# A change to a kernel

A Trainium2 kernel in Tile. Each change is traced through the code before it is run; then its result is given, and at the end why.

## The inputs

From the reference program:

~~~python
D_MODEL = 1024
BATCH = 1
SEQ = 256
DEPTH = 2
HEAD_DIM = 64
ROPE_THETA = 10000.0
LN_EPS = 1e-5
A_HEADS = 8
IDX_HEADS = 8
IDX_DIM = 32
DSA_TOPK = 256
DSA_Q_BLOCK = 128
B_HEADS = 8
MOBA_BLOCK = 256
MOBA_TOPK = 3
MOBA_Q_CHUNK = 32
C_HEADS = 16
DILATED_CFG = ((128, 1), (512, 4), (2048, 16))
BAND_BLOCK = 128
D_FF = 2816
N_EXPERTS = 8
TOP_K = 2
D_FF_EXPERT = 3584
MOE_BLOCK = 256
DEEPNORM_ALPHA = (2 * DEPTH) ** 0.25
DEEPNORM_BETA = (8 * DEPTH) ** -0.25
N_EVEN = (DEPTH + 1) // 2
N_ODD = DEPTH // 2
EVEN_SPLITS = (A_HEADS * HEAD_DIM, HEAD_DIM, HEAD_DIM, IDX_HEADS * IDX_DIM, IDX_DIM, IDX_HEADS,
               B_HEADS * HEAD_DIM, B_HEADS * HEAD_DIM, B_HEADS * HEAD_DIM)
EVEN_IN = sum(EVEN_SPLITS)
EVEN_MIX = (A_HEADS + B_HEADS) * HEAD_DIM
ODD_MIX = C_HEADS * HEAD_DIM
ODD_IN = 3 * ODD_MIX
kernel_name = 'hybrid_dsa_moba_dilated_deepnorm_moe'
F32 = jnp.float32
_drawn_inputs = setup_inputs
def setup_inputs(seed: int = 0) -> dict:
    key = jax.random.key(seed)
    ks = jax.random.split(key, 20)
    def nrm(k, shape, scale):
        return jax.random.normal(k, shape, F32) * scale
    beta = DEEPNORM_BETA
    hd = HEAD_DIM
    even_col = jnp.concatenate([
        jnp.ones((A_HEADS * hd + hd,), F32), jnp.full((hd,), beta, F32),
        jnp.ones((IDX_HEADS * IDX_DIM + IDX_DIM + IDX_HEADS + 2 * B_HEADS * hd,), F32),
        jnp.full((B_HEADS * hd,), beta, F32)])
    odd_col = jnp.concatenate([jnp.ones((2 * ODD_MIX,), F32), jnp.full((ODD_MIX,), beta, F32)])
    d = D_MODEL
    return {
        'x': nrm(ks[0], (BATCH, SEQ, d), 1.0),
        'even_w_in': nrm(ks[1], (N_EVEN, d, EVEN_IN), d ** -0.5) * even_col,
        'even_w_out': nrm(ks[2], (N_EVEN, EVEN_MIX, d), EVEN_MIX ** -0.5 * beta),
        'even_ln1_g': 1.0 + nrm(ks[3], (N_EVEN, d), 0.02),
        'even_ln1_b': nrm(ks[4], (N_EVEN, d), 0.02),
        'even_w1': nrm(ks[5], (N_EVEN, d, D_FF), d ** -0.5),
        'even_w3': nrm(ks[6], (N_EVEN, d, D_FF), d ** -0.5),
        'even_w2': nrm(ks[7], (N_EVEN, D_FF, d), D_FF ** -0.5 * beta),
        'even_ln2_g': 1.0 + nrm(ks[8], (N_EVEN, d), 0.02),
        'even_ln2_b': nrm(ks[9], (N_EVEN, d), 0.02),
        'odd_w_in': nrm(ks[10], (N_ODD, d, ODD_IN), d ** -0.5) * odd_col,
        'odd_w_out': nrm(ks[11], (N_ODD, ODD_MIX, d), ODD_MIX ** -0.5 * beta),
        'odd_ln1_g': 1.0 + nrm(ks[12], (N_ODD, d), 0.02),
        'odd_ln1_b': nrm(ks[13], (N_ODD, d), 0.02),
        'odd_router': nrm(ks[14], (N_ODD, d, N_EXPERTS), d ** -0.5),
        'odd_w1': nrm(ks[15], (N_ODD, N_EXPERTS, d, D_FF_EXPERT), d ** -0.5),
        'odd_w3': nrm(ks[16], (N_ODD, N_EXPERTS, d, D_FF_EXPERT), d ** -0.5),
        'odd_w2': nrm(ks[17], (N_ODD, N_EXPERTS, D_FF_EXPERT, d), D_FF_EXPERT ** -0.5 * beta),
        'odd_ln2_g': 1.0 + nrm(ks[18], (N_ODD, d), 0.02),
        'odd_ln2_b': nrm(ks[19], (N_ODD, d), 0.02),
    }
def setup_inputs(seed=0):
    import zlib
    import numpy as np
    out = dict(_drawn_inputs(seed))
    spreads = {}
    factors = {}
    for name, (base, spread) in spreads.items():
        noise = np.random.default_rng([zlib.crc32(name.encode()), seed]).standard_normal(out[name].shape)
        drawn = base * np.exp(spread * noise) if base else spread * noise
        out[name] = __import__('jax').numpy.asarray(drawn.astype(out[name].dtype))
    for name, factor in factors.items():
        out[name] = (out[name] * factor).astype(out[name].dtype)
    return out
~~~

## The kernel

This version passes the check below. Parts that the changes do not touch are left out, as marked.

~~~python
from contextlib import ExitStack, nullcontext
import concourse.bass as bass
import concourse.tile as tile
from concourse import mybir
from concourse._compat import with_exitstack
F32 = mybir.dt.float32
F32R = mybir.dt.float32r
BF16 = mybir.dt.bfloat16
U32 = mybir.dt.uint32
I32 = mybir.dt.int32
AF = mybir.ActivationFunctionType
ALU = mybir.AluOpType
AX = mybir.AxisListType.X
PSUM = bass.MemoryType.PSUM
P = 128
D = 1024
T = 256
KT = D // P
HD = 64
NEG = -1e30
LN_EPS = 1e-5
DEPTH = 2
ALPHA = (2 * DEPTH) ** 0.25
D_FF = 2816
N_EXP = 8
D_FFE = 3584
DSA_K = 64
Q_A, K_A, V_A, I_Q, I_K, I_W, Q_B, K_B, V_B, E_IN = 0, 512, 576, 640, 896, 928, 936, 1448, 1960, 2472
C_ID, C_ZERO, C_TRI, C_D0, C_D1 = 0, 128, 256, 384, 512
C_C64, C_S64, C_C32, C_S32 = 768, 896, 1024, 1088
C_IOTA, C_PW, C_I8, C_UP, C_N = 1152, 1280, 1288, 1296, 1424
def constants():
    import numpy as np
    c = np.zeros((P, C_N), np.float32)
    p = np.arange(P)
    c[:, C_ID:C_ID + P] = np.eye(P)
    i, j = np.arange(T)[:, None], np.arange(T)[None, :]
    causal = j <= i
    neg = np.float32(NEG)
    c[:, C_TRI:C_TRI + P] = np.where(causal, np.float32(0), neg)[:P, :P]
    n = (causal & (i - j <= 128)).astype(np.int64)
    n += causal & ((i - j) % 4 == 0)
    n += causal & ((i - j) % 16 == 0)
    m = np.where(n > 0, np.float32(HD ** 0.5) * np.log(np.maximum(n, 1)).astype(np.float32), neg).astype(np.float32)
    c[:, C_D0:C_D0 + P] = m[:P, :P]
    c[:, C_D1:C_D1 + T] = m[P:, :]
    for dim, cc, cs in ((64, C_C64, C_S64), (32, C_C32, C_S32)):
        inv = np.float32(10000.0) ** (-np.arange(0, dim, 2, dtype=np.float32) / np.float32(dim))
        ang = np.arange(T, dtype=np.float32)[:, None] * inv[None, :]
        co, si = np.cos(ang), np.sin(ang)
        for h in range(2):
            s = slice(h * P, h * P + P)
            c[:, cc + h * dim:cc + (h + 1) * dim] = np.concatenate([co[s], co[s]], 1)
            c[:, cs + h * dim:cs + (h + 1) * dim] = np.concatenate([-si[s], si[s]], 1)
    c[:, C_IOTA:C_IOTA + P] = np.arange(1, P + 1)
    c[:, C_UP:C_UP + P] = (p[:, None] < p[None, :])
    c[:, C_PW] = -0.5
    c[:, C_PW + 1] = LN_EPS
    c[:, C_I8:C_I8 + 8] = np.arange(8)
    return c
def cols(n, m=4):
    return [(c, min(512, n - c), m) for c in range(0, n, 512)]
GRIDS = {
# ... lines 64 to 68 left out
ROWS = {n: {"even_w2": D_FF, "odd_w2": D_FFE}.get(n, D) for n in GRIDS}
def tiled(name, w):
    import numpy as np
    out = []
    for one in w:
        for c, n, m in GRIDS[name]:
            out.append(one[:, c:c + n].reshape(-1, m, P, n).transpose(0, 2, 1, 3).reshape(-1))
    return np.concatenate(out)
class Tiles:
    def __init__(self, name, ap, rows, base=0):
        self.grid, self.ap, self.rows, self.base = GRIDS[name], ap, rows, base
    def __getitem__(self, e):
        t = object.__new__(Tiles)
        t.grid, t.ap, t.rows = self.grid, self.ap, self.rows
        t.base = self.base + e * self.rows * sum(n for _, n, _ in self.grid)
        return t
    def at(self, r0, nr, c0, ncol):
        off = self.base
        for c, n, m in self.grid:
            if c <= c0 < c + n:
                break
            off += self.rows * n
        off += (r0 // m) * P * m * n + (r0 % m) * n + c0 - c
        if ncol == n:
            ap = [[m * n, P], [1, nr * n]]
        else:
            ap = [[m * n, P], [n, nr], [1, ncol]]
        return bass.AP(tensor=self.ap.tensor, offset=self.ap.offset + off, ap=ap)
@with_exitstack
def trunk(ctx: ExitStack, tc: tile.TileContext, a, out, R=6, WB=5, NF=16):
    nc = tc.nc
    V, A, G, TE = nc.vector, nc.scalar, nc.gpsimd, nc.tensor
    W = {n: Tiles(n, a[n], rows) for n, rows in ROWS.items()}
    cp = ctx.enter_context(tc.tile_pool(name="cp", bufs=1))
    rawp = ctx.enter_context(tc.tile_pool(name="rawp", bufs=1))
    wp = ctx.enter_context(tc.tile_pool(name="wp", bufs=WB))
    xp = ctx.enter_context(tc.tile_pool(name="xp", bufs=1))
    gbp = ctx.enter_context(tc.tile_pool(name="gbp", bufs=2))
    fp = ctx.enter_context(tc.tile_pool(name="fp", bufs=1))
    sm = ctx.enter_context(tc.tile_pool(name="sm", bufs=4))
    acc_p = ctx.enter_context(tc.tile_pool(name="acc_p", bufs=4, space=PSUM))
    wk_p = ctx.enter_context(tc.tile_pool(name="wk_p", bufs=4, space=PSUM))
    uid, late = [0], []
    def nm(s):
        uid[0] += 1
        return f"{s}_{uid[0]}"
    def bank(pool, tag):
        return pool.tile([P, 512], F32, tag=tag, name=nm(tag))
    fa = lambda s: fp.tile([P, 512], F32, tag="f", name=nm(s), bufs=NF)
    fb = lambda s: fp.tile([P, 512], F32R, tag="f", name=nm(s), bufs=NF)
    def big(s, dt=F32):
        return rawp.tile([P, 2048], dt, tag=s, name=nm(s), bufs=1).rearrange("p (k t) -> p k t", k=KT)
    acc = lambda: bank(acc_p, "acc")
    wk = lambda: bank(wk_p, "wk")
    cst = cp.tile([P, C_UP], F32, name="cst")
    x0 = xp.tile([P, 2, D], F32, tag="x", name="x0", bufs=2)
    upb = cp.tile([P, 2 * P], BF16, name="upb")
    V.memset(upb, 1.0)
    nc.sync.dma_start(cst[:, :P], a["const"][:, :P])
    def load_x(h):
        nc.sync.dma_start(x0[:, h, :], a["x"][0, h * P:(h + 1) * P, :])
    def warm(ps, n):
        for _ in range(n):
            TE.matmul(ps[:, :2 * P], lhsT=upb[:, P:], rhs=upb, start=True, stop=True)
    load_x(0)
    ident = cst[:, C_ID:C_ID + P]
    def raw():
        slot = "raw"
        if late:
            slot = late.pop(0)
            if slot == "x":
                return xp.tile([P, 2 * D], F32, tag="x", name=nm("raw"), bufs=2)
            late.append(slot)
        return rawp.tile([P, 2048], F32, tag=slot, name=nm("raw"), bufs=R if slot == "raw" else 1)
    def load(w, r0, nr, c0, ncol):
        t = raw()
        v = t[:, :nr * ncol].rearrange("p (k f) -> p k f", k=nr)
        src = w.at(r0, nr, c0, ncol)
        nc.sync.dma_start(v if len(src.shape) == 3 else t[:, :nr * ncol], src)
        return v
    def parts(v, hi, lo, by):
        A.activation(hi, v, AF.Copy)
        by.tensor_sub(lo, v, hi.bitcast(F32))
        return hi, lo
    def split(v, by=V):
        _, k, n = v.shape
        t = [wp.tile([P, 1024], F32R, tag=q, name=nm(q)) for q in ("hi", "lo")]
        return parts(v, *(q[:, :k * n].rearrange("p (k f) -> p k f", k=k) for q in t), by)
    def mm3(o, sh, sl, wh, wl, first, last):
        TE.matmul(o, lhsT=sh, rhs=wh, start=first, stop=False)
        TE.matmul(o, lhsT=sh, rhs=wl, start=False, stop=False)
        TE.matmul(o, lhsT=sl, rhs=wh, start=False, stop=last)
    def pieces(w, c0, ncol, n, m=4):
        for r in range(0, KT, m):
            v = load(w, r, m, c0, ncol)
            for q in range(0, m, n):
                yield (r + q, *split(v[:, q:q + n, :]))
    def ahead(w, c0, ncol, r=0):
        v = load(w, r, 4, c0, ncol)
        if r == 0:
            return [(q, *parts(v[:, q:q + 1, :], *(fb(x).rearrange("p (k f) -> p k f", k=1)[:, :, :ncol] for x in ("hi", "lo")), G))
                    for q in range(4)]
        return [(r + q, *split(v[:, q:q + 2, :], G)) for q in (0, 2)]
    def products(o, s, k, wh, wl, late=False):
        n = wh.shape[2]
        if late:
            for j in range(wh.shape[1]):
                for q in range(2):
                    TE.matmul(o[:, :n], lhsT=s(k + j)[q], rhs=wh[:, j, :], start=k + j + q == 0, stop=False)
            for j in range(wh.shape[1]):
                TE.matmul(o[:, :n], lhsT=s(k + j)[0], rhs=wl[:, j, :], start=False, stop=k + j == KT - 1)
            return
        for j in range(wh.shape[1]):
            sh, sl = s(k + j)
            mm3(o[:, :n], sh, sl, wh[:, j, :], wl[:, j, :], k + j == 0, k + j == KT - 1)
    def up(outs, w, c0, ncol, sta, ws=None, between=None):
        if ws is None:
            for q in pieces(w, c0, ncol, 2):
                for o, s in zip(outs, sta):
                    products(o, s, *q)
                yield
        else:
            for i in range(len(sta)):
                for q in ws:
                    products(outs[i], sta[i], *q)
                if i == 0 and between:
                    between()
    def run(*gens):
        for g in gens:
            yield from g
    def step(g, n=1):
        for _ in range(n):
            next(g, None)
    def end(g):
        for _ in g:
            pass
    def bcast(w, q=nc.gpsimd):
        t = gbp.tile([P, D], F32, tag="gb", name=nm("gb"))
        q.dma_start(t, bass.AP(tensor=w.tensor, offset=w.offset, ap=[[0, P], [1, D]]))
        return t
    def to_T(x, h, th, tl):
        for g in range(0, KT, 4):
            ps = wk()
            for j in range(4):
                TE.transpose(ps[:, j * P:(j + 1) * P], x[:, (g + j) * P:(g + j + 1) * P], ident)
            pv = ps.rearrange("p (k t) -> p k t", k=4)
            oh = th[h][:, g:g + 4, :]
            A.activation(oh, pv, AF.Copy)
            V.tensor_sub(tl[h][:, g:g + 4, :], pv, oh.bitcast(F32))
    def layer_norm(xin, f, gt, bt, xo):
        st = sm.tile([P, 2, 6], F32, tag="st", name=nm("st"), bufs=2)
        z = [xo[:, d * 512:d * 512 + 512] for d in range(2)]
        for d in range(2):
            V.scalar_tensor_tensor(z[d], xin[:, d * 512:d * 512 + 512], ALPHA, f[d], op0=ALU.mult, op1=ALU.add)
            V.bn_stats(st[:, d, :], z[d])
        return norm(z, st, gt, bt, xo)
    def norm(z, st, gt, bt, xo):
        mv = sm.tile([P, 2], F32, tag="mv", name=nm("mv"))
        V.bn_aggr(mv, st.rearrange("p a b -> p (a b)"))
        ve = sm.tile([P, 1], F32, tag="ve", name=nm("ve"))
        V.tensor_scalar(ve, mv[:, 1:2], LN_EPS, None, op0=ALU.add)
        rs = sm.tile([P, 1], F32, tag="rs", name=nm("rs"))
# ... lines 231 to 237 left out
        return i.ins, pw.ins
    def rope(dst, ps, h, nh, dim, cc, cs):
        hf = dim // 2
        co = cst[:, cc + h * dim:cc + (h + 1) * dim].unsqueeze(1).broadcast_to([P, nh, dim])
        s0 = cst[:, cs + h * dim:cs + h * dim + hf].unsqueeze(1).broadcast_to([P, nh, hf])
        s1 = cst[:, cs + h * dim + hf:cs + (h + 1) * dim].unsqueeze(1).broadcast_to([P, nh, hf])
        t = fa("rt")[:, :nh * dim].rearrange("p (n d) -> p n d", n=nh)
        V.tensor_mul(t[:, :, :hf], ps[:, :, hf:], s0)
        V.tensor_mul(t[:, :, hf:], ps[:, :, :hf], s1)
        V.tensor_mul(dst, ps, co)
        V.tensor_add(dst, dst, t)
    def blocks_T(src, nb, dst, b0, h):
        ps = wk()
        for j in range(nb):
            TE.transpose(ps[:, j * P:(j + 1) * P], src[:, j * P:(j + 1) * P], ident)
        A.activation(dst[:, b0:b0 + nb, h * P:(h + 1) * P],
                     ps[:, :nb * P].rearrange("p (k t) -> p k t", k=nb), AF.Copy)
    def heads(hs, oh, ol, more=0):
        def scores(two):
            ss = [wk(), wk()]
            for f, t, n in ((0, P, P), (P, T, T)):
                for s, (pair, e, qT, kT, vs, m0, m1) in zip(ss, two):
                    r = slice(e * HD, (e + 1) * HD)
                    TE.matmul(s[:, f:f + n], lhsT=qT[r, f:t], rhs=kT[r, :n], start=True, stop=True)
            return ss
        def probs(hd, s):
            pair, e, qT, kT, vs, m0, m1 = hd
            sb = fa("sb")[:, :P + T]
            mx = sm.tile([P, 2], F32, tag="mx", name=nm("mx"))
# ... lines 267 to 271 left out
            su = sm.tile([P, 2], F32, tag="su", name=nm("su"))
            A.activation(sb[:, :P], sb[:, :P], AF.Exp, bias=mx[:, 0:1], scale=-1.0, accum_out=su[:, 0:1])
            A.activation(sb[:, P:], sb[:, P:], AF.Exp, bias=mx[:, 1:2], scale=-1.0, accum_out=su[:, 1:2])
            rc = sm.tile([P, 2], F32, tag="rc", name=nm("rc"))
# ... lines 276 to 279 left out
        def turned(e, s, sb):
            for j in range(3):
                TE.transpose(s[:, j * P:(j + 1) * P], sb[:, j * P:(j + 1) * P], ident)
            pb = fa("pb")[:, :P + T]
            (A.copy if e == 0 else V.tensor_copy)(pb, s[:, :P + T])
            return pb
        def values(two, ss, pbs):
            pair = two[0][0]
            for h, js in ((1, (0, 1)), (0, (0,))):
                for j in js:
                    for e, (hd, pb) in enumerate(zip(two, pbs)):
                        TE.matmul(ss[h][e * HD:(e + 1) * HD, 3 * P:], lhsT=hd[4][j], rhs=pb[:, (h + j) * P:(h + j + 1) * P],
                                  start=j == 0, stop=j == js[-1])
                o, c = ss[h][:, 3 * P:], slice(h * P, (h + 1) * P)
                A.activation(oh[:, pair, c], o, AF.Copy)
                V.tensor_sub(ol[:, pair, c], o, oh[:, pair, c].bitcast(F32))
        pairs = [hs[i:i + 2] for i in range(0, len(hs), 2)]
        begun = []
        def begin():
            if pairs:
                two = pairs.pop(0)
                ss = scores(two)
                begun.append((two, ss, [probs(hd, s) for hd, s in zip(two, ss)]))
        for _ in range(1 + more):
            begin()
        while begun:
# ... lines 306 to 316 left out
            else:
                yield
    def out_proj(w, oh, ol, accs, groups):
        n = 0
        for g in groups:
# ... lines 322 to 334 left out
    def new_xT():
        return [[xp.tile([P, KT, P], F32R, tag=f"xT{q}{h}", name=nm("xT")) for h in range(2)] for q in range(2)]
    def halves(th, tl):
        return [lambda k, h=h: (th[h][:, k, :], tl[h][:, k, :]) for h in range(2)]
    w_in = W["even_w_in"][0]
    xTh, xTl = new_xT()
    sta = halves(xTh, xTl)
    ps = [acc(), acc()]
# ... lines 343 to 364 left out
    iw = sm.tile([P, 2, 8], F32, tag="iw", name="iw", bufs=1)
# ... lines 366 to 382 left out
    rt = cp.tile([P, KT, N_EXP], F32, name="rt")
    up_f = fa("up")[:, :P]
    nc.sync.dma_start(up_f, a["const"][:, C_UP:])
    V.tensor_copy(upb[:, :P], up_f)
    def proj_heads(w, c0, dst, b0, ws=None, between=None):
        ps = [acc(), acc()]
        yield from up(ps, w, c0, 512, sta, ws, between)
        for h in range(2):
            q = fa("qr").rearrange("p (n d) -> p n d", n=8)
            rope(q, ps[h].rearrange("p (n d) -> p n d", n=8), h, 8, HD, C_C64, C_S64)
            blocks_T(q.rearrange("p n d -> p (n d)"), 4, dst, b0, h)
    def proj_v(w, c0, dst, o0):
        ps = [acc(), acc()]
        yield from up(ps, w, c0, 512, sta)
        for h in range(2):
            A.activation(dst[:, h, o0:o0 + 512], ps[h], AF.Copy)
    tri0 = cst[:, C_TRI:C_TRI + P]
    def index(h):
# ... lines 401 to 417 left out
        for i in range(DSA_K // 8):
            m8 = sm.tile([P, 8], F32, tag="m8", name=nm("m8"))
# ... lines 420 to 425 left out
    def weave(main, filler, n=1):
        for _ in main:
            step(filler, n)
    def weave2(main, filler, limit):
        n = 0
        for i, _ in enumerate(main):
            if i % 3 == 2 and n < limit:
                step(filler)
                n += 1
# ... lines 435 to 437 left out
    def head_list(pairs, qT, kT, vv, m0, m1):
        return [(i, e, qT[:, i, :], kT[:, i, :], [vv[:, h, i * P + e * HD:i * P + (e + 1) * HD] for h in range(2)],
                 m0, m1) for i in pairs for e in range(2)]
# ... lines 441 to 451 left out
    w1, w3, w2 = W["even_w1"][0], W["even_w3"][0], W["even_w2"][0]
# ... lines 453 to 459 left out
    accs = [[acc(), acc()] for h in range(2)]
    op = out_proj(W["even_w_out"][0], oh, ol, accs, [(4, 5), (6, 7), (0, 1, 2, 3)])
    ws = ahead(w1, *chunks[0])
# ... lines 463 to 465 left out
    def finish_ln(accs, xin, gt, bt):
        xo = xp.tile([P, 2, D], F32, tag="x", name=nm("x"), bufs=2)
        th, tl = new_xT()
        layer_norm(xin[:, 0, :], accs[0], gt, bt, xo[:, 0, :])
        to_T(xo[:, 0, :], 0, th, tl)
        i = layer_norm(xin[:, 1, :], accs[1], gt, bt, xo[:, 1, :])
        return xo, halves(th, tl), lambda: to_T(xo[:, 1, :], 1, th, tl), i
    x1, sta, rest, (behind, _) = finish_ln(accs, x0, g1, b1)
    def swiglu(items, ws, between=None, behind=None, next_ws=None, tail=False):
        def gate_T(it, g):
            n = it[4]
            gs = []
            for q in g:
                pt = wk()
                for j in range(n // P):
                    TE.transpose(pt[:, j * P:(j + 1) * P], q[:, j * P:(j + 1) * P], ident)
                gh, gl = fb("gh"), fb("gl")
                A.activation(gh[:, :n], pt[:, :n], AF.Copy)
                V.tensor_sub(gl[:, :n], pt[:, :n], gh[:, :n].bitcast(F32))
                gs.append((gh, gl))
            return gs
        def down(it, gs, fill=iter(())):
            w1, w3, w2, c0, n, sta, accs, first, last, pre, post = it
            nr = n // P
            accs = accs()
            for r in range(0, nr, 2) if not last else [0]:
                ws = []
                m = 1 if tail and it is items[-1] else 2
                for q in range(r, nr if last else r + 2, m):
                    v = load(w2, c0 // P + q, m, 0, D)
                    ws += [split(v[:, j:j + 1, :]) for j in range(m)]
                for i, (gh, gl) in enumerate(gs):
                    for d in range(2):
                        for j, (wh, wl) in enumerate(ws):
                            s = slice((r + j) * P, (r + j + 1) * P)
                            c = slice(d * 512, (d + 1) * 512)
                            mm3(accs[i][d], gh[:, s], gl[:, s], wh[:, 0, c], wl[:, 0, c],
                                first and r + j == 0, last and r + j == nr - 1)
                            step(fill)
            end(fill)
            if post:
                post()
        prev = after = None
        for it in items:
# ... lines 510 to 513 left out
            if fill:
# ... lines 515 to 518 left out
                else:
                    end(fill)
            sta = sta()
            p1 = [wk() for _ in sta]
            u = up(p1, w1, c0, n, sta, ws, between)
            step(u, 2)
            if prev:
                gs = gate_T(*prev)
            end(u)
            s = [fa("sl") for _ in sta]
# ... lines 529 to 531 left out
            if prev and not held:
                down(prev[0], gs)
            p3 = [wk() for _ in sta]
            with tc.issue_after(behind) if ws else nullcontext():
                end(up(p3, w3, c0, n, sta))
            ws = None
            if held:
                down(prev[0], gs)
            for q, p in zip(s, p3):
                V.tensor_mul(q[:, :n], q[:, :n], p[:, :n])
# ... lines 542 to 545 left out
    accs = [[acc(), acc()] for h in range(2)]
    odd_in = W["odd_w_in"][0]
    ws = swiglu([(w1, w3, w2, c0, n, lambda: sta, lambda: accs, i == 0, i == len(chunks) - 1, None, None)
            for i, (c0, n) in enumerate(chunks)], ws, rest, behind, lambda r=0: ahead(odd_in, 0, 512, r))
    x2, sta, rest, (behind, _) = finish_ln(accs, x1, g2, b2)
# ... lines 551 to 556 left out
    ol = big("ol", F32R)
    def proj(g, ws=None, between=None):
        return run(proj_heads(w_in, g * 512, qT, 4 * g, ws, between), proj_heads(w_in, D + g * 512, kT, 4 * g),
                   proj_v(w_in, 2 * D + g * 512, vv, g * 512))
# ... lines 561 to 563 left out
    p1 = proj(1)
    weave(dil(range(4), 0), p1)
    end(p1)
    accs = [[acc(), acc()] for h in range(2)]
    op = out_proj(W["odd_w_out"][0], oh, ol, accs, [(0, 1), (2, 3), (4, 5, 6, 7)])
    w1, w3, w2 = (W[q] for q in ("odd_w1", "odd_w3", "odd_w2"))
    ws = ahead(w1[0], 0, 512)
# ... lines 571 to 574 left out
    x3 = xp.tile([P, 2, D], F32, tag="x", name="x3", bufs=2)
# ... lines 576 to 578 left out
    mask, slot, top = [], [], []
    pw2 = wk()
    io8 = cst[:, C_I8:C_I8 + 8]
    xh, xl = ([t.rearrange("p k t -> p (k t)") for t in q] for q in new_xT())
    for h in range(2):
# ... lines 584 to 595 left out
        with tc.issue_after(behind):
            ls = sm.tile([P, 8], F32, tag="ls", name=nm("ls"), bufs=2)
            V.tensor_copy(ls, lg[:, :8])
            m8 = sm.tile([P, 8], F32, tag="m8", name=nm("m8"))
            i8 = sm.tile([P, 8], U32, tag="i8", name=nm("i8"), bufs=2)
            V.max(m8, ls)
            V.max_index(i8, m8, ls)
            fi = sm.tile([P, 8], F32, tag="fi", name=nm("fi"), bufs=2)
            V.tensor_copy(fi, i8)
            mb = [cp.tile([P, 8], BF16, name=nm("mb")) for _ in range(2)]
# ... lines 606 to 612 left out
    for h in range(2):
        pc = acc()
# ... lines 615 to 620 left out
        mk = sm.tile([P, 8], F32, tag="mk", name=nm("mk"), bufs=2)
        V.tensor_add(mk, mask[h][0], mask[h][1])
        s = cp.tile([P, 8], F32, name=nm("slot"))
        behind = V.scalar_tensor_tensor(s, pc[:, :8], 1.0, mk, op0=ALU.add, op1=ALU.mult).ins
        slot.append(s)
    pc = acc()
    mms = [m for q in mask for m in q]
    for i, m in enumerate(mms):
        TE.matmul(pc[:, :8], lhsT=upb[:, P:], rhs=m, start=i == 0, stop=i == len(mms) - 1)
    count = cp.tile([P, 8], F32, name="count")
    most = cp.tile([1, 1], I32, name="most")
    mx = sm.tile([1, 1], F32, tag="gs", name="mx")
    gg = []
    with tc.issue_after(behind):
        V.tensor_copy(count, pc[:, :8])
        V.tensor_reduce(mx, count[0:1, :], axis=AX, op=ALU.max)
        V.tensor_copy(most, mx)
        for h in range(2):
            m8 = top[h]
            d = sm.tile([P, 4], F32, tag="d", name=nm("d"), bufs=2)
            V.tensor_sub(d[:, 0:1], m8[:, 1:2], m8[:, 0:1])
            A.activation(d[:, 1:2], d[:, 0:1], AF.Exp)
            V.tensor_scalar(d[:, 2:3], d[:, 1:2], 1.0, None, op0=ALU.add)
            V.reciprocal(d[:, 3:4], d[:, 2:3])
            V.tensor_mul(d[:, 2:3], d[:, 1:2], d[:, 3:4])
            gt = cp.tile([P, 8], F32, name=nm("gt"))
            V.tensor_scalar(gt, mask[h][0], d[:, 3:4], None, op0=ALU.mult)
            V.scalar_tensor_tensor(gt, mask[h][1], d[:, 2:3], gt, op0=ALU.mult, op1=ALU.add)
            t = cp.tile([P, 8, 2], F32R, name=nm("gg"))
            A.activation(t[:, :, 0], gt, AF.Copy)
            V.tensor_sub(t[:, :, 1], gt, t[:, :, 0].bitcast(F32))
            gg.append(t)
    zacc = [[acc(), acc()] for h in range(2)]
    def residual():
        identr = fb("identr")[:, :P]
        A.activation(identr, ident, AF.Copy)
        for h in range(2):
            for d in range(2):
                v = x3[:, h, d * 512:(d + 1) * 512]
                hi, lo = fb("xa"), fb("xb")
                A.activation(hi, v, AF.Copy, scale=ALPHA)
                V.scalar_tensor_tensor(lo, v, ALPHA, hi.bitcast(F32), op0=ALU.mult, op1=ALU.subtract)
                TE.matmul(zacc[h][d], lhsT=identr, rhs=hi, start=True, stop=False)
                TE.matmul(zacc[h][d], lhsT=identr, rhs=lo, start=False, stop=False)
    iota = cst[:, C_IOTA:C_IOTA + P]
    state = {}
    new_y = lambda: xp.tile([P, 2, D], F32R, tag="x", name=nm("y"), bufs=2)
    def overflow():
        ws = [raw() for _ in range(2)]
        fs = [fa("more") for _ in range(4)] + [fb("more") for _ in range(2)]
        ys, m = new_y(), fs[3]
        with tc.If(nc.values_load(most, min_val=0, max_val=T) > P):
            over, nth, n = [m[:, 8 * i:8 * i + 8] for i in range(3)]
            V.tensor_scalar(over, count, P + 0.5, None, op0=ALU.is_gt)
            V.tensor_copy(n[:, 0:1], over[:, 0:1])
            for i in range(1, N_EXP):
                V.tensor_add(n[:, i:i + 1], n[:, i - 1:i], over[:, i:i + 1])
            V.tensor_mul(nth, n, over)
            for r in range(3):
                more(r, nth, m[:, 32:64], *ws, *fs, ys)
    def more(r, nth, m, wa, xg, wd0, wd1, g, _, fo, fg, ys):
        wd = wd0, wd1
        g = g[:, :P]
        one, t, col = [m[:, 8 * i:8 * i + 8] for i in range(3)]
        V.tensor_scalar(one, nth, float(r + 1), None, op0=ALU.is_equal)
        def pick(dst, src):
            V.tensor_mul(t, src, one)
            V.tensor_reduce(dst, t, axis=AX, op=ALU.add)
        ei = sm.tile([1, 1], I32, tag="ei", name=nm("ei"), bufs=1)
        pick(col[:, 2:3], io8)
        V.tensor_copy(ei, col[0:1, 2:3])
        e = nc.values_load(ei, min_val=0, max_val=N_EXP - 1)
        oneh = fo[:, :T].rearrange("p (h s) -> p h s", h=2)
        gate = [fg[:, 2 * h:2 * h + 2] for h in range(2)]
        for h in range(2):
            pick(col[:, h:h + 1], slot[h])
            V.tensor_scalar(col[:, h:h + 1], col[:, h:h + 1], float(-P), None, op0=ALU.add)
            V.tensor_scalar(oneh[:, h, :], iota, col[:, h:h + 1], None, op0=ALU.is_equal)
            for i in range(2):
                pick(col[:, 3 + i:4 + i], gg[h][:, :, i].bitcast(F32))
            V.tensor_copy(gate[h], col[:, 3:5])
        for k in range(KT):
            ps = wk()
            for i, xs in enumerate((xh[0], xh[1], xl[0], xl[1])):
                TE.matmul(ps[:, :P], lhsT=xs[:, k * P:(k + 1) * P], rhs=oneh[:, i % 2, :], start=i == 0, stop=i == 3)
            V.tensor_copy(xg[:, k * P:(k + 1) * P], ps[:, :P])
        y = xg[:, D:]
        V.memset(y, 0.0)
        v1, v3 = (a[q].rearrange("e (c r p k f) -> e c r p k f", c=D_FFE // 512, r=2, p=P, k=4)
                  for q in ("odd_w1", "odd_w3"))
        v2 = a["odd_w2"].rearrange("e (c r p k d) -> e c r p k d", c=D_FFE // 512, r=2, p=P, k=2)
        with tc.For_i(0, D_FFE // 512, 1) as c:
            for q in range(4):
                more_block(e, c, q, v1, v3, v2, wa, wd, xg, y, g)
        add_up([y[:, :512], y[:, 512:]], *by_slot(oneh, gate, fo[:, T:]), ys)
    def more_block(e, c, q, v1, v3, v2, wa, wd, xg, y, g):
            for j, w in enumerate((v1, v3)):
                for r in range(2):
                    nc.gpsimd.dma_start(
                        wa[:, j * D + r * 512:j * D + (r + 1) * 512].rearrange("p (k f) -> p k f", k=4),
                        w[bass.ds(e, 1), bass.ds(c, 1), r, :, :, q * P:(q + 1) * P].rearrange("e c p k f -> p (e c k) f"))
            for d in range(2):
                nc.gpsimd.dma_start(wd[d], v2[bass.ds(e, 1), bass.ds(c, 1), q // 2, :, q % 2, d * 512:d * 512 + 512].rearrange(
                    "e c p d -> p (e c d)"))
            ps = wk()
            for j in range(2):
                for k in range(KT):
                    TE.matmul(ps[:, j * P:(j + 1) * P], lhsT=wa[:, j * D + k * P:j * D + (k + 1) * P],
                              rhs=xg[:, k * P:(k + 1) * P], start=k == 0, stop=k == KT - 1)
            A.activation(g, ps[:, :P], AF.Silu)
            V.tensor_mul(g, g, ps[:, P:T])
            for d in range(2):
                c = slice(d * 512, (d + 1) * 512)
                ps = wk()
                TE.matmul(ps, lhsT=g, rhs=wd[d], start=True, stop=True)
                V.tensor_add(y[:, c], y[:, c], ps)
    def gather(e):
        oneh = fb("oneh").rearrange("p (h j s) -> p h j s", h=2, j=2)
        for h in range(2):
            for j in range(2):
                V.tensor_scalar(oneh[:, h, j, :], iota, slot[h][:, e + j:e + j + 1], None, op0=ALU.is_equal)
        xg = []
        for k in range(KT):
            ps = wk()
            for i, xs in enumerate((xh, xl)):
                for h in range(2):
                    TE.matmul(ps[:, i * T:(i + 1) * T], lhsT=xs[h][:, k * P:(k + 1) * P],
                              rhs=oneh[:, h].rearrange("p j s -> p (j s)"), start=h == 0, stop=h == 1)
            t = fb("xg")
            yield
            (A.copy if k % 2 else V.tensor_copy)(t, ps)
            xg.append(t.rearrange("p (a s) -> p a s", a=2))
        state["xg"], state["oneh"] = xg, oneh
    def begin(e):
        if e % 2 == 0:
            yield from gather(e)
        j = e % 2
        ssl = slice(j * P, (j + 1) * P)
        xg, oneh = state["xg"], state["oneh"]
        state["sta", e] = [lambda k: (xg[k][:, 0, ssl], xg[k][:, 1, ssl])]
        state["ot", e] = by_slot(oneh[:, :, j, :], [g[:, e, :] for g in gg], fb("ot")[:, :T])
    def by_slot(oneh, gate, ot):
        gs = sm.tile([P, 1], F32, tag="gs", name=nm("gs"))
        ps = wk()
        for h in range(2):
            TE.transpose(ps[:, h * P:(h + 1) * P], oneh[:, h, :].bitcast(F32), ident)
        for h in range(2):
            TE.matmul(ps[:, T:T + 2], lhsT=oneh[:, h, :], rhs=gate[h], start=h == 0, stop=h == 1)
        A.activation(ot, ps[:, :T], AF.Copy)
        V.tensor_copy(gs, ps[:, T:T + 1])
        V.tensor_add(gs, gs, ps[:, T + 1:T + 2])
        return ot, gs
    def e_acc(e):
        if ("acc", e) not in state:
            state["acc", e] = [[wk(), wk()]]
        return state["acc", e]
    def add_up(ys, ot, gs, y, last=False):
        for d in range(2):
            c = slice(d * 512, (d + 1) * 512)
            p = ys[d]
            yh, yl = y[:, 0, c], y[:, 1, c]
            A.activation(yh, p, AF.Copy, scale=gs)
            V.scalar_tensor_tensor(yl, p, gs, yh.bitcast(F32), op0=ALU.mult, op1=ALU.subtract)
            for h in range(2):
                s = slice(h * P, (h + 1) * P)
                TE.matmul(zacc[h][d], lhsT=ot[:, s], rhs=yh, start=False, stop=False)
                TE.matmul(zacc[h][d], lhsT=ot[:, s], rhs=yl, start=False, stop=last)
    def combine(e):
        add_up(state["acc", e][0], *state["ot", e], new_y(), e == N_EXP - 1)
    items = []
    for e in range(N_EXP):
        ch = [(c, 512) for c in range(0, D_FFE, 512)]
        if e == N_EXP - 1:
            ch[-1:] = [(D_FFE - 512, 256), (D_FFE - 256, 256)]
        for i, (c, n) in enumerate(ch):
            first, last = i == 0, i == len(ch) - 1
            pre = (lambda e=e: begin(e) if e % 2 == 0 else end(begin(e))) if first else residual if e == 0 and i == 2 else overflow if (e, i) == (5, 1) else None
            items.append((w1[e], w3[e], w2[e], c, n, lambda e=e: state["sta", e], lambda e=e: e_acc(e), first, last,
                          pre, (lambda e=e: combine(e)) if last else None))
    swiglu(items, ws, behind=behind, tail=True)
    xo = xp.tile([P, 2, D], F32, tag="x", name="xo", bufs=2)
    stats = []
    for h in range(2):
        st, mv, ve, rs, nm_ = [sm.tile([P, n], F32, tag=q, name=nm(q), bufs=b)
# ... lines 805 to 825 left out
_INS = ["x", "even_w_in", "even_w_out", "even_ln1_g", "even_ln1_b", "even_w1", "even_w3", "even_w2", "even_ln2_g",
        "even_ln2_b", "odd_w_in", "odd_w_out", "odd_ln1_g", "odd_ln1_b", "odd_router", "odd_w1", "odd_w3", "odd_w2",
        "odd_ln2_g", "odd_ln2_b"]
def kernel(**inputs):
# ... lines 830 to 834 left out
    for name in _INS:
# ... lines 836 to 840 left out
        args[name] = nc.dram_tensor(f"in_{name}", v.shape, mybir.dt.from_np(v.dtype), kind="ExternalInput").ap()
    arrays["in_const"] = constants()
    args["const"] = nc.dram_tensor("in_const", (P, C_N), F32, kind="ExternalInput").ap()
    out = nc.dram_tensor("out_0", (1, T, D), F32, kind="ExternalOutput").ap()
# ... lines 845 to 849 left out
~~~

## The check

Each version is built for the chip and then run in the instruction-level simulator with its race detector on. The run must end, and the outputs must be finite and agree with the reference within bounds. A version can fail by a data race, a semaphore race, a deadlock, NaN or inf, wrong values, a read of memory that it has not written, or a refusal by the build. The simulator fills memory that was never written with NaN and refuses most reads of bytes that still belong to an earlier tile. Tile gives a tile its slot at its first write; tiles of one tag take their slots in the order in which the code first writes them, while other ready work may be reordered; a deadlock over slots is found when the kernel is built. The race detector takes semaphore waits and drains, with what follows from them, as order. Queue order serves between TensorE's matmuls and transposes, except in the row-tile case below; on another engine it does not order a compute instruction's write after an earlier compute instruction's read, whatever the distance. It also counts as data races, when nothing orders them, two engines on one PSUM bank and 32-partition quadrant, reads included; two matmuls from different row tiles of one tiling mode into one bank and quadrant; and two Pool instructions in which different Q7 cores both read or both write the same 16 partitions, the cores being counted from each operand's start partition. A wait on an engine's compute instruction covers its earlier compute instructions. Most reads of SBUF or PSUM bytes last written under another tensor's name are refused, padding included.

## Change 1, to the kernel above

~~~diff
--- before.py
+++ after.py
@@ -28,7 +28,9 @@
 Q_A, K_A, V_A, I_Q, I_K, I_W, Q_B, K_B, V_B, E_IN = 0, 512, 576, 640, 896, 928, 936, 1448, 1960, 2472
 C_ID, C_ZERO, C_TRI, C_D0, C_D1 = 0, 128, 256, 384, 512
 C_C64, C_S64, C_C32, C_S32 = 768, 896, 1024, 1088
-C_IOTA, C_PW, C_I8, C_UP, C_N = 1152, 1280, 1288, 1296, 1424
+C_IOTA, C_PW, C_I8, C_LIM, C_UP, C_N = 1152, 1280, 1288, 1296, 1304, 1432
+CAP = (128, 128, 128, 128, 64, 64, 64, 64)
+FIRST = 1 << 20
 def constants():
     import numpy as np
     c = np.zeros((P, C_N), np.float32)
@@ -57,6 +59,7 @@
     c[:, C_PW] = -0.5
     c[:, C_PW + 1] = LN_EPS
     c[:, C_I8:C_I8 + 8] = np.arange(8)
+    c[:, C_LIM:C_LIM + 8] = 8 * (np.array(CAP) + 1) - 0.5 + FIRST * (np.arange(8) == 0)
     return c
 def cols(n, m=4):
     return [(c, min(512, n - c), m) for c in range(0, n, 512)]
@@ -94,6 +97,22 @@
         else:
             ap = [[m * n, P], [n, nr], [1, ncol]]
         return bass.AP(tensor=self.ap.tensor, offset=self.ap.offset + off, ap=ap)
+class Picked(Tiles):
+    def __init__(self, name, ap, rows, number):
+        super().__init__(name, ap, rows)
+        self.number = number
+    def at(self, r0, nr, c0, ncol):
+        off = 0
+        for c, n, m in self.grid:
+            if c <= c0 < c + n:
+                break
+            off += self.rows * n
+        off += r0 // m * P * m * n
+        v = self.ap[bass.ds(self.number(), 1), off:off + P * m * n]
+        if ncol == n:
+            return v.rearrange("e (p x) -> p (e x)", p=P)[:, r0 % m * n:(r0 % m + nr) * n]
+        v = v.rearrange("e (p k f) -> p (e k) f", p=P, k=m)
+        return v[:, r0 % m:r0 % m + nr, c0 - c:c0 - c + ncol]
 @with_exitstack
 def trunk(ctx: ExitStack, tc: tile.TileContext, a, out, R=6, WB=5, NF=16):
     nc = tc.nc
@@ -193,6 +212,15 @@
                     products(outs[i], sta[i], *q)
                 if i == 0 and between:
                     between()
+    def up2(o, ws, c0, ncol, sta):
+        for r in (0, 4):
+            vs = [load(w, r, 4, c0, ncol) for w in ws]
+            for k in range(4):
+                for i, v in enumerate(vs):
+                    TE.matmul(o[i * 64:(i + 1) * 64, :ncol], lhsT=sta(r + k, i), rhs=v[:, k, :], start=r + k == 0,
+                              stop=r + k == KT - 1)
+                if k % 2:
+                    yield
     def run(*gens):
         for g in gens:
             yield from g
@@ -474,6 +502,12 @@
     def swiglu(items, ws, between=None, behind=None, next_ws=None, tail=False):
         def gate_T(it, g):
             n = it[4]
+            if isinstance(it[0], tuple):
+                pt, t = wk(), fa("gt")
+                for j in range(n // P):
+                    TE.transpose(pt[:, j * P:(j + 1) * P], g[0][:, j * P:(j + 1) * P], ident)
+                A.copy(t[:, :n], pt[:, :n])
+                return t
             gs = []
             for q in g:
                 pt = wk()
@@ -488,6 +522,21 @@
             w1, w3, w2, c0, n, sta, accs, first, last, pre, post = it
             nr = n // P
             accs = accs()
+            if isinstance(w1, tuple):
+                for r in range(0, nr, 2):
+                    ws = [load(w, c0 // P + r, 2, 0, D) for w in w2]
+                    for j in range(2):
+                        for d in range(2):
+                            for i, w in enumerate(ws):
+                                s = slice((r + j) * P + i * 64, (r + j) * P + (i + 1) * 64)
+                                TE.matmul(accs[0][d][i * 64:(i + 1) * 64, :], lhsT=gs[:, s],
+                                          rhs=w[:, j, d * 512:(d + 1) * 512], start=first and r + j == 0,
+                                          stop=last and r + j == nr - 1)
+                            step(fill)
+                end(fill)
+                if post:
+                    post()
+                return
             for r in range(0, nr, 2) if not last else [0]:
                 ws = []
                 m = 1 if tail and it is items[-1] else 2
@@ -520,7 +569,8 @@
                     end(fill)
             sta = sta()
             p1 = [wk() for _ in sta]
-            u = up(p1, w1, c0, n, sta, ws, between)
+            two = isinstance(w1, tuple)
+            u = up2(p1[0], w1, c0, n, sta[0]) if two else up(p1, w1, c0, n, sta, ws, between)
             step(u, 2)
             if prev:
                 gs = gate_T(*prev)
@@ -533,7 +583,7 @@
                 down(prev[0], gs)
             p3 = [wk() for _ in sta]
             with tc.issue_after(behind) if ws else nullcontext():
-                end(up(p3, w3, c0, n, sta))
+                end(up2(p3[0], w3, c0, n, sta[0]) if two else up(p3, w3, c0, n, sta))
             ws = None
             if held:
                 down(prev[0], gs)
@@ -627,14 +677,32 @@
     mms = [m for q in mask for m in q]
     for i, m in enumerate(mms):
         TE.matmul(pc[:, :8], lhsT=upb[:, P:], rhs=m, start=i == 0, stop=i == len(mms) - 1)
-    count = cp.tile([P, 8], F32, name="count")
-    most = cp.tile([1, 1], I32, name="most")
+    over, place = [cp.tile([P, 8], F32, name=q) for q in ("over", "place")]
+    tmp = fa("tmp")
+    key = tmp[:, :8]
+    pi = sm.tile([P, 8], U32, tag="i8", name="pi", bufs=2)
+    number = cp.tile([1, 8], I32, name="number")
+    most = number[:, 0:1]
     mx = sm.tile([1, 1], F32, tag="gs", name="mx")
-    gg = []
+    slot0, slots, gg = slot, [], []
+    def by_place(dst, src, which):
+        t = fa("pl")[:, :64].rearrange("p (q e) -> p q e", q=8)
+        V.tensor_mul(t, which, src.unsqueeze(1).broadcast_to([P, 8, 8]))
+        V.tensor_reduce(dst, t, axis=AX, op=ALU.add)
     with tc.issue_after(behind):
-        V.tensor_copy(count, pc[:, :8])
-        V.tensor_reduce(mx, count[0:1, :], axis=AX, op=ALU.max)
+        V.scalar_tensor_tensor(key, pc[:, :8], 8.0, io8, op0=ALU.mult, op1=ALU.add)
+        V.tensor_scalar(key[:, 0:1], key[:, 0:1], float(FIRST), None, op0=ALU.add)
+        m8 = sm.tile([P, 8], F32, tag="m8", name=nm("m8"))
+        V.max(m8, key)
+        V.max_index(pi, m8, key)
+        V.tensor_copy(place, pi)
+        V.tensor_copy(number, place[0:1, :])
+        V.tensor_tensor(over, m8, cst[:, C_LIM:C_LIM + 8], op=ALU.is_gt)
+        V.tensor_reduce(mx, over[0:1, :], axis=AX, op=ALU.max)
         V.tensor_copy(most, mx)
+        which = fa("which")[:, :64].rearrange("p (q e) -> p q e", q=8)
+        V.tensor_tensor(which, place.unsqueeze(2).broadcast_to([P, 8, 8]), io8.unsqueeze(1).broadcast_to([P, 8, 8]),
+                        op=ALU.is_equal)
         for h in range(2):
             m8 = top[h]
             d = sm.tile([P, 4], F32, tag="d", name=nm("d"), bufs=2)
@@ -643,12 +711,16 @@
             V.tensor_scalar(d[:, 2:3], d[:, 1:2], 1.0, None, op0=ALU.add)
             V.reciprocal(d[:, 3:4], d[:, 2:3])
             V.tensor_mul(d[:, 2:3], d[:, 1:2], d[:, 3:4])
-            gt = cp.tile([P, 8], F32, name=nm("gt"))
+            gt, gs = [tmp[:, 16 * h + 8 * i:16 * h + 8 * i + 8] for i in (1, 2)]
+            q = cp.tile([P, 8], F32, name=nm("slots"))
             V.tensor_scalar(gt, mask[h][0], d[:, 3:4], None, op0=ALU.mult)
             V.scalar_tensor_tensor(gt, mask[h][1], d[:, 2:3], gt, op0=ALU.mult, op1=ALU.add)
+            by_place(gs, gt, which)
+            by_place(q, slot0[h], which)
+            slots.append(q)
             t = cp.tile([P, 8, 2], F32R, name=nm("gg"))
-            A.activation(t[:, :, 0], gt, AF.Copy)
-            V.tensor_sub(t[:, :, 1], gt, t[:, :, 0].bitcast(F32))
+            A.activation(t[:, :, 0], gs, AF.Copy)
+            V.tensor_sub(t[:, :, 1], gs, t[:, :, 0].bitcast(F32))
             gg.append(t)
     zacc = [[acc(), acc()] for h in range(2)]
     def residual():
@@ -669,32 +741,35 @@
         ws = [raw() for _ in range(2)]
         fs = [fa("more") for _ in range(4)] + [fb("more") for _ in range(2)]
         ys, m = new_y(), fs[3]
-        with tc.If(nc.values_load(most, min_val=0, max_val=T) > P):
-            over, nth, n = [m[:, 8 * i:8 * i + 8] for i in range(3)]
-            V.tensor_scalar(over, count, P + 0.5, None, op0=ALU.is_gt)
+        with tc.If(nc.values_load(most, min_val=0, max_val=1) > 0):
+            nth, n = [m[:, 8 * i:8 * i + 8] for i in range(2)]
             V.tensor_copy(n[:, 0:1], over[:, 0:1])
             for i in range(1, N_EXP):
                 V.tensor_add(n[:, i:i + 1], n[:, i - 1:i], over[:, i:i + 1])
             V.tensor_mul(nth, n, over)
-            for r in range(3):
+            for r in range(4):
                 more(r, nth, m[:, 32:64], *ws, *fs, ys)
     def more(r, nth, m, wa, xg, wd0, wd1, g, _, fo, fg, ys):
         wd = wd0, wd1
         g = g[:, :P]
-        one, t, col = [m[:, 8 * i:8 * i + 8] for i in range(3)]
+        one, t, col, t2 = [m[:, 8 * i:8 * i + 8] for i in range(4)]
         V.tensor_scalar(one, nth, float(r + 1), None, op0=ALU.is_equal)
         def pick(dst, src):
             V.tensor_mul(t, src, one)
             V.tensor_reduce(dst, t, axis=AX, op=ALU.add)
         ei = sm.tile([1, 1], I32, tag="ei", name=nm("ei"), bufs=1)
-        pick(col[:, 2:3], io8)
+        pick(col[:, 2:3], place)
         V.tensor_copy(ei, col[0:1, 2:3])
         e = nc.values_load(ei, min_val=0, max_val=N_EXP - 1)
         oneh = fo[:, :T].rearrange("p (h s) -> p h s", h=2)
         gate = [fg[:, 2 * h:2 * h + 2] for h in range(2)]
+        for q, cap in enumerate(CAP):
+            if q == 0 or cap != CAP[q - 1]:
+                V.memset(t2[:, q:], float(cap))
+        pick(col[:, 5:6], t2)
         for h in range(2):
-            pick(col[:, h:h + 1], slot[h])
-            V.tensor_scalar(col[:, h:h + 1], col[:, h:h + 1], float(-P), None, op0=ALU.add)
+            pick(col[:, h:h + 1], slots[h])
+            V.tensor_sub(col[:, h:h + 1], col[:, h:h + 1], col[:, 5:6])
             V.tensor_scalar(oneh[:, h, :], iota, col[:, h:h + 1], None, op0=ALU.is_equal)
             for i in range(2):
                 pick(col[:, 3 + i:4 + i], gg[h][:, :, i].bitcast(F32))
@@ -712,7 +787,7 @@
         with tc.For_i(0, D_FFE // 512, 1) as c:
             for q in range(4):
                 more_block(e, c, q, v1, v3, v2, wa, wd, xg, y, g)
-        add_up([y[:, :512], y[:, 512:]], *by_slot(oneh, gate, fo[:, T:]), ys)
+        add_up([y[:, :512], y[:, 512:]], *by_slot(oneh, gate, 1, fo[:, T:], col[:, 6:7]), ys)
     def more_block(e, c, q, v1, v3, v2, wa, wd, xg, y, g):
             for j, w in enumerate((v1, v3)):
                 for r in range(2):
@@ -734,41 +809,69 @@
                 ps = wk()
                 TE.matmul(ps, lhsT=g, rhs=wd[d], start=True, stop=True)
                 V.tensor_add(y[:, c], y[:, c], ps)
-    def gather(e):
-        oneh = fb("oneh").rearrange("p (h j s) -> p h j s", h=2, j=2)
+    def gather(qs):
+        n = len(qs) * P
+        oneh = fb("oneh")[:, :2 * n].rearrange("p (h j s) -> p h j s", h=2, s=P)
         for h in range(2):
-            for j in range(2):
-                V.tensor_scalar(oneh[:, h, j, :], iota, slot[h][:, e + j:e + j + 1], None, op0=ALU.is_equal)
+            for j, q in enumerate(qs):
+                s = slot0[h][:, 0:1] if q == 0 else slots[h][:, q:q + 1]
+                V.tensor_scalar(oneh[:, h, j, :], iota, s, None, op0=ALU.is_equal)
         xg = []
         for k in range(KT):
             ps = wk()
             for i, xs in enumerate((xh, xl)):
                 for h in range(2):
-                    TE.matmul(ps[:, i * T:(i + 1) * T], lhsT=xs[h][:, k * P:(k + 1) * P],
+                    TE.matmul(ps[:, i * n:(i + 1) * n], lhsT=xs[h][:, k * P:(k + 1) * P],
                               rhs=oneh[:, h].rearrange("p j s -> p (j s)"), start=h == 0, stop=h == 1)
-            t = fb("xg")
             yield
-            (A.copy if k % 2 else V.tensor_copy)(t, ps)
-            xg.append(t.rearrange("p (a s) -> p a s", a=2))
-        state["xg"], state["oneh"] = xg, oneh
-    def begin(e):
-        if e % 2 == 0:
-            yield from gather(e)
-        j = e % 2
-        ssl = slice(j * P, (j + 1) * P)
-        xg, oneh = state["xg"], state["oneh"]
-        state["sta", e] = [lambda k: (xg[k][:, 0, ssl], xg[k][:, 1, ssl])]
-        state["ot", e] = by_slot(oneh[:, :, j, :], [g[:, e, :] for g in gg], fb("ot")[:, :T])
-    def by_slot(oneh, gate, ot):
-        gs = sm.tile([P, 1], F32, tag="gs", name=nm("gs"))
+            if k * n % T == 0:
+                t = fb("xg")
+            v = t[:, k * n % T * 2:][:, :2 * n]
+            (A.copy if k % 2 else V.tensor_copy)(v, ps[:, :2 * n])
+            xg.append(v.rearrange("p (a s) -> p a s", a=2))
+        for j, q in enumerate(qs):
+            ssl = slice(j * P, (j + 1) * P)
+            state["sta", q] = [lambda k, ssl=ssl: (xg[k][:, 0, ssl], xg[k][:, 1, ssl])]
+            state["oneh", q] = oneh[:, :, j, :]
+    def gather2(q):
+        oneh = fb("oneh")[:, :2 * P].rearrange("p (h s) -> p h s", h=2)
+        for h in range(2):
+            for j in range(2):
+                V.tensor_scalar(oneh[:, h, j * 64:(j + 1) * 64], iota[:, :64], slots[h][:, q + j:q + j + 1], None,
+                                op0=ALU.is_equal)
+        xg = []
+        for g in range(0, KT, 4):
+            ps = wk()
+            for k in range(g, g + 4):
+                for i, xs in enumerate((xh[0], xh[1], xl[0], xl[1])):
+                    TE.matmul(ps[:, (k - g) * P:(k - g + 1) * P], lhsT=xs[:, k * P:(k + 1) * P], rhs=oneh[:, i % 2, :],
+                              start=i == 0, stop=i == 3)
+                yield
+            t = fa("xg")
+            (V.tensor_copy if g else A.copy)(t, ps)
+            xg.append(t)
+        state["sta", q] = [lambda k, j: xg[k // 4][:, k % 4 * P + j * 64:][:, :64]]
+        state["oneh", q] = oneh
+    def begin(qs):
+        if CAP[qs[0]] == 64:
+            yield from gather2(qs[0])
+        elif ("sta", qs[0]) not in state:
+            yield from gather(qs)
+        q = qs[0]
+        n = P // CAP[q]
+        state["ot", q] = by_slot(state["oneh", q], [g[:, q:q + n, :].rearrange("p a b -> p (a b)") for g in gg], n,
+                                 fb("ot")[:, :T], sm.tile([P, 1], F32, tag="gs", name=nm("gs")))
+    def by_slot(oneh, gate, n, ot, gs):
         ps = wk()
         for h in range(2):
             TE.transpose(ps[:, h * P:(h + 1) * P], oneh[:, h, :].bitcast(F32), ident)
         for h in range(2):
-            TE.matmul(ps[:, T:T + 2], lhsT=oneh[:, h, :], rhs=gate[h], start=h == 0, stop=h == 1)
+            TE.matmul(ps[:, T:T + 2 * n], lhsT=oneh[:, h, :], rhs=gate[h], start=h == 0, stop=h == 1)
         A.activation(ot, ps[:, :T], AF.Copy)
-        V.tensor_copy(gs, ps[:, T:T + 1])
-        V.tensor_add(gs, gs, ps[:, T + 1:T + 2])
+        for j in range(n):
+            r, c = slice(j * P // n, (j + 1) * P // n), T + 2 * j
+            V.tensor_copy(gs[r, :], ps[r, c:c + 1])
+            V.tensor_add(gs[r, :], gs[r, :], ps[r, c + 1:c + 2])
         return ot, gs
     def e_acc(e):
         if ("acc", e) not in state:
@@ -785,18 +888,37 @@
                 s = slice(h * P, (h + 1) * P)
                 TE.matmul(zacc[h][d], lhsT=ot[:, s], rhs=yh, start=False, stop=False)
                 TE.matmul(zacc[h][d], lhsT=ot[:, s], rhs=yl, start=False, stop=last)
-    def combine(e):
-        add_up(state["acc", e][0], *state["ot", e], new_y(), e == N_EXP - 1)
+    def combine(e, last):
+        add_up(state["acc", e][0], *state["ot", e], new_y(), last)
+    def picked(q):
+        if q == 0:
+            return [W[n][0] for n in ("odd_w1", "odd_w3", "odd_w2")]
+        got = []
+        def at():
+            if not got:
+                got.append(nc.values_load(number[0:1, q:q + 1], engines=[mybir.EngineType.SP], min_val=0,
+                                          max_val=N_EXP - 1))
+            return got[0]
+        return [Picked(n, a[n], ROWS[n], at) for n in ("odd_w1", "odd_w3", "odd_w2")]
     items = []
-    for e in range(N_EXP):
+    order = [[0], [6, 7], [1, 2], [2], [4, 5], [3]]
+    for j, qs in enumerate(order):
+        q = qs[0]
         ch = [(c, 512) for c in range(0, D_FFE, 512)]
-        if e == N_EXP - 1:
+        if j == len(order) - 1:
             ch[-1:] = [(D_FFE - 512, 256), (D_FFE - 256, 256)]
+        ws3 = list(zip(picked(q), picked(q + 1))) if CAP[q] == 64 else picked(q)
         for i, (c, n) in enumerate(ch):
             first, last = i == 0, i == len(ch) - 1
-            pre = (lambda e=e: begin(e) if e % 2 == 0 else end(begin(e))) if first else residual if e == 0 and i == 2 else overflow if (e, i) == (5, 1) else None
-            items.append((w1[e], w3[e], w2[e], c, n, lambda e=e: state["sta", e], lambda e=e: e_acc(e), first, last,
-                          pre, (lambda e=e: combine(e)) if last else None))
+            pre = None
+            if first:
+                pre = (lambda qs=qs: end(begin(qs))) if q == 2 else lambda qs=qs: begin(qs)
+            elif (j, i) == (0, 2):
+                pre = residual
+            elif (j, i) == (3, 1):
+                pre = overflow
+            items.append((*ws3, c, n, lambda q=q: state["sta", q], lambda q=q: e_acc(q), first, last, pre,
+                          (lambda q=q, l=j == len(order) - 1: combine(q, l)) if last else None))
     swiglu(items, ws, behind=behind, tail=True)
     xo = xp.tile([P, 2, D], F32, tag="x", name="xo", bufs=2)
     stats = []
~~~

### Trace

1. Hunks in order.
- Constants: `C_LIM` at 1296, `C_UP` 1304, `C_N` 1432; `CAP`, `FIRST`; eight limit columns.
- `Picked`: a weight source whose expert number is a register value.
- `up2`: two experts at once, outputs at partitions 0:64 and 64:128 of one bank, raw F32 weights.
- `gate_T`, `down`, the `up` calls: tuple branches.
- Router tail: `over`, `place`, `number`, `tmp`, `which`, `pl`, `slots`; tags `f`, `i8`, `m8`, `gs`.
- `overflow`/`more`: limits by place, four rounds, `t2`, `col` 5 and 6.
- `gather`, `gather2`, `begin`, `by_slot`: one-hots, `xg`, `ot`, gates.
- `combine`, `picked`, `order`, items: six groups replace eight experts.

2. Constants. `cst` is `[P, C_UP]`, so 1304 columns contain `C_LIM` 1296:1304. `up_f` is 128 wide, and `a["const"][:, C_UP:]` gives 1432 − 1304 = 128. The load of `cst` beyond column 128 is left out, so its range cannot be confirmed. If it is written with `C_UP`, it covers the new columns.

3. Sorting. `key = 8*count + e`, with 2^20 added to column 0. Could fp32 blur it? The largest value is 1048576 + 2048, and the limit 1048576 + 1031.5 needs 21 integer bits and one fractional bit: exact. Keys differ in e, so no ties reach `V.max_index`. Expert 0 always lands at place 0. Count 128 gives at most 1024 + 7 = 1031 < 1031.5, and 129 gives at least 1032. For cap 64, 64 gives at most 519 < 519.5, and 65 gives at least 520. The thresholds are exact.

4. Operands there. `V.scalar_tensor_tensor(key, pc[:, :8], 8.0, io8, ...)` has one PSUM tensor input and one SBUF input, legal for VectorE. All rows of `pc` hold the counts, since `lhsT=upb[:, P:]` is all ones, so `place` is full on 128 partitions. `m8` is one more tile of a four-buffer tag; with both kept `top` tiles that makes three. `over` is written from `m8` before the loop rebinds the name. `pi` takes a third turn in a two-buffer tag whose earlier tiles have no visible later use.

5. `most = number[:, 0:1]` overwrites place 0's number. Is that number read? `picked(0)` returns `W[n][0]`, and `more` takes its expert from `place`, not `number`. The overwrite is harmless, and `values_load(most, min 0, max 1) > 0` reads 0 or 1.

6. By place. `which[p,q,e] = place[q]==e`; `by_place` multiplies and reduces the last axis, `[P,8,8]` to `[P,8]`. Columns of `tmp`: key 0:8; h=0 uses 8:16 and 16:24; h=1 uses 24:32 and 32:40. There is no overlap. Each `pl` has 64 of 512 columns. `gg` and `slots` are then both by place.

7. Tag `f`, 16 slots. `ws` from `ahead` holds 8. `tmp`, `which` and four `pl` add 6, and `gather([0])` adds oneh and 4 `xg`. That exceeds 16, but `tmp`, `which`, `pl` end with VectorE and ScalarE work that needs nothing later, so they free in order. `gather([1,2])` takes 9 while `[6,7]` holds 2 `xg` and an `ot`. During `[2]` the set is 8 `xg`, one `ot`, one `sl` and six overflow tiles: 16, the same as the old expert 5. The loop parts between are left out, but the counts do not grow.

8. `gather`, n = 128. k=0: offset 0, new `t`; k=1: `128 % 256 * 2 = 256`, columns 256:512; k=7: the same half of the fourth tile. n = 256: a new tile each k, offset 0. `ps` holds hi at 0:n and lo at n:2n, matching `(a s)`. The start flag of the second half clears bits only after the first half's pair finished, and data stay.

9. `gather2`. Columns 0:64 of each half are place q, 64:128 place q+1, from `iota[:, :64]` = 1..64. Four groups of four matmuls fill one bank one after another, each ending before the next starts. The hi and lo parts sum in PSUM, giving F32 `xg`. `sta(k, j)` reads `k % 4 * 128 + j*64`; k=5, j=1 gives tile 1 columns 192:256, which is right.

10. `up2`. For k: i=0 writes partitions 0:64, i=1 64:128 of one bank, start at r+k=0. Does the second start erase the first's bits? The Trainium skill's PSUM page states that `first_mm` clears the bank only on the quadrants written, and 0:64 and 64:128 share none. All matmuls have K=128 from partition 0, so they differ in column tile, not row tile. That closes both the clearing and the row-tile collision. Both operands are F32.

11. `down` tuple. `gate_T` turns 128 slots by 512 features into four 128-blocks; block r+j columns `i*64` are expert i. For r=2, j=1, i=1, slice 448:512, weight rows `c0//P + 3`. Start only at block 0 of the first chunk, stop at block 3 of the last. Both halves of `accs[0][d]` are filled before `add_up` reads 128 rows.

12. `Picked.at`. odd_w1: chunk 3, r0=4: off = 3·1024·512 + 1·128·4·512, matching `v1`'s `(c r p k f)`. odd_w2: n=1024, m=2, r0=27, nr=1: block 13 and columns 1024:2048, in bounds of 14 blocks. The last 256-wide loads take the three-dimensional branch, `c0 - c` = 256. `v[:, ...]` is 2-D otherwise, which `load` handles with `t[:, :nr * ncol]`. The 2-D shape of `a["odd_w1"]` is supported by its `"e (...)"` rearranges.

13. Registers. `at` loads on SP once per place, seven in all, after `number` was written; Tile tracks that read. Place 2's value is loaded before the `If` and used after it. The old `e` already crosses into a `For_i` body, so a value outliving a block boundary has precedent. SP waiting on the router holds back later weight loads; item 0's loads are static, and the router needs none of those behind. No cycle appears.

14. `by_slot`. For n=2, gates are `[P,4]`, columns T:T+4; rows 0:64 take T, T+1 and rows 64:128 take T+2, T+3. Starts at partition 64 are legal, and both ranges of `gs` are written before the 128-row use. In `more`, `col[:, 6:7]` is free; `m[:, 32:64]` splits into exactly four eights.

15. Overflow rounds. Total picks are 512. All four of places 4..7 over 64 need 7·65 = 455, leaving 57, so place 0 cannot also exceed 128; place 1 over 128 would need 519. At most four places are over. Place 4's count is at most 512/4 = 128, and place 0 or 1 has at most 256, so one further block of 128 is enough. `t2` holds 128 for 0..3 and 64 for 4..7, and `slots - cap` meets `iota` properly.

16. PSUM `wk`, four banks: two accumulators plus one `ps` of `gather2` held across yields, with `down` using only the accumulators. `p1` and `p3` are one each. The full group is four, as before.

17. Group order covers 0, 6+7, 1, 2, 4+5, 3, each once. `residual` at (0,2) starts `zacc` before `combine(0)`; the closing flag is on place 3. Place 2 is built by `gather([1,2])`, and `("sta", 2)` skips the second gather.

18. Space: the persistent small tiles grow by tens of bytes; the total cannot be formed.

19. Weighing: no fault was met. The riskiest new access is the dynamic SP weight load of `Picked`, bounded by `max_val=N_EXP - 1` and matching the grid. The two half-bank groups close on the quadrant rule. Remaining doubt lies in the hidden loop head, the hidden `cst` load and the builder's handling of the sliced dynamic view. The forecast is a pass.

Verdict before the run: it passes the check (chance of passing: 77 in 100).

### Result

The version passed the check. It also gave the right result on a Trainium2 chip.

## Why change 1 passed

A near version deadlocked:

~~~text
DeadlockException: Deadlock detected!
Tile gs_1598_7368 (needed by I-7132, BassTileConditionalBlock from kernel.py::744) is waiting for a slot of tag 'gs' of pool 'sm' (bufs=4); only 1 of that tag's slots is held (by gs_1529_6931), but this control-flow block can't start until as many are free as its body uses.
Tile hi_1689_8194 (needed by I-8196, InstActivation from kernel.py::169) is waiting for a slot of tag 'hi' of pool 'wp' (bufs=5); all of that tag's slots are held by hi_1671_8133, hi_1673_8143, hi_1679_8164, hi_1681_8174, hi_1687_8190.
If the tiles on a line above must be live at the same time, raise bufs= for their tag or give some of them another tag.
[cut]
~~~

From that version to this one:

~~~diff
--- before.py
+++ after.py
@@ -788,5 +788,5 @@
             for q in range(4):
                 more_block(e, c, q, v1, v3, v2, wa, wd, xg, y, g)
-        add_up([y[:, :512], y[:, 512:]], *by_slot(oneh, gate, 1, fo[:, T:]), ys)
+        add_up([y[:, :512], y[:, 512:]], *by_slot(oneh, gate, 1, fo[:, T:], col[:, 6:7]), ys)
     def more_block(e, c, q, v1, v3, v2, wa, wd, xg, y, g):
             for j, w in enumerate((v1, v3)):
@@ -861,7 +861,6 @@
         n = P // CAP[q]
         state["ot", q] = by_slot(state["oneh", q], [g[:, q:q + n, :].rearrange("p a b -> p (a b)") for g in gg], n,
-                                 fb("ot")[:, :T])
-    def by_slot(oneh, gate, n, ot):
-        gs = sm.tile([P, 1], F32, tag="gs", name=nm("gs"))
+                                 fb("ot")[:, :T], sm.tile([P, 1], F32, tag="gs", name=nm("gs")))
+    def by_slot(oneh, gate, n, ot, gs):
         ps = wk()
         for h in range(2):
~~~

The place most easily broken is the slot count of tag `gs`, four buffers, around the `If` in `overflow`. The body is traced with `for r in range(4)`, and each `more` ends in `by_slot`. The near version's `by_slot` made its own `gs` tile, so the body used four slots. At item (3, 1) the gate tile of place 2 is still needed by its `combine`. The message says one `gs` slot is held and that the block "can't start until as many are free as its body uses". One held leaves three free of four, and the body wants four. That rule comes from the message, not from a skill page. The held tile is likely place 2's; the message does not say whose it is. The waiting `hi` tile is likely a consequence, since the unstarted block stops the work behind it.

Here `by_slot(oneh, gate, 1, fo[:, T:], col[:, 6:7])` writes the gate into already held scratch, and the printed code now allocates `gs` tiles only outside the body, in `begin` and for `mx` in the router tail, so the body needs none. The kernel before the change also allocated inside `by_slot`, but `range(3)` protected it: three plus one held is four. `col[:, 6:7]` is legal storage: `pick` writes columns 0 to 5, of which column 5 holds the cap, and 6 is otherwise unused.

The trace in hindsight. The forecast was right, but no step closed the risk that the near version exposes. Step 14 came closest: "`col[:, 6:7]` is free" is true, but `gs` slots were not counted against four rounds. Steps 7 and 16 counted tag `f` and `wk` only.

Step 12, "The last 256-wide loads take the three-dimensional branch, `c0 - c` = 256", holds for only one of the two 256-wide chunks. `D_FFE - 512` starts a grid block, so `c0 - c` is 0 there; `D_FFE - 256` gives 256.

Steps 2, 7 and 13 leaned on left-out lines (the `cst` load, the `swiglu` loop head) or on precedent. The result settles that this build accepts the sliced dynamic views, the register values and the half-bank matmuls.

To carry over. When a change adds rounds to an unrolled body inside a `tc.If`, count, for each tag that has a tile held across the body, every tile that the body allocates plus those held across it against `bufs`, helper functions included.
